# Deferring the channel sums of the first quarter's layer norm after the attention output projection, with retuned pacing and engine choice

A Trainium2 kernel in Tile, reviewed for correctness before it was run.

## The reference

~~~python
import math
import jax, jax.numpy as jnp
from jax import lax
import numpy as np
D_MODEL = 1024
BATCH = 1
SEQ = 1024
DEPTH = 2
DEC_BATCH = 1
DEC_SEQ = 32
PAST_LEN = 256
CHUNK = 64
N_A_LAYERS = DEPTH // 2
N_B_LAYERS = DEPTH - N_A_LAYERS
M_HEADS = 8
M_DV = D_MODEL // M_HEADS
M_DK = M_DV // 2
A_SPLITS = (M_HEADS * M_DK, 2 * M_HEADS * M_DK, 2 * M_HEADS * M_DK + M_HEADS * M_DV,
            2 * M_HEADS * M_DK + 2 * M_HEADS * M_DV, 2 * M_HEADS * M_DK + 2 * M_HEADS * M_DV + M_HEADS)
A_PROJ = 2 * M_HEADS * M_DK + 2 * M_HEADS * M_DV + 2 * M_HEADS
WINDOW = 128
WIN_CHUNKS = WINDOW // CHUNK
N_Q_HEADS = 16
N_KV_HEADS = 2
HEAD_DIM = 64
GROUP = N_Q_HEADS // N_KV_HEADS
D_ATT = N_Q_HEADS * HEAD_DIM
D_FF = ((8 * D_MODEL // 3 + 255) // 256) * 256
DEEPNORM_ALPHA = (2 * DEPTH) ** 0.25
DEEPNORM_BETA = (8 * DEPTH) ** -0.25
LN_EPS = 1e-5
HEAD_NORM_EPS = 1e-6
kernel_name = "yoco_mlstm_swa_sink_alibi_deepnorm_step"
F32 = jnp.float32
def layer_norm(x, g, b):
    xf = x.astype(F32)
    mu = jnp.mean(xf, -1, keepdims=True)
    var = jnp.mean(jnp.square(xf - mu), -1, keepdims=True)
    return ((xf - mu) * lax.rsqrt(var + LN_EPS) * g.astype(F32) + b.astype(F32)).astype(x.dtype)
def swiglu(x, w_gu, w_down):
    g, u = jnp.split(x @ w_gu, 2, axis=-1)
    return (jax.nn.silu(g) * u) @ w_down
def mlstm_chunk(q, k, v, ig, lf, C0, n0, m0):
    L = q.shape[2]
    b = jnp.cumsum(lf, axis=-1)
    causal = jnp.tril(jnp.ones((L, L), bool))
    log_d = jnp.where(causal, b[..., :, None] - b[..., None, :] + ig[..., None, :], -jnp.inf)
    inter = b + m0[..., None]
    m = jnp.maximum(inter, jnp.max(log_d, -1))
    d = jnp.exp(log_d - m[..., None])
    w_inter = jnp.exp(inter - m)
    qk = jnp.einsum('bhtd,bhsd->bhts', q, k) * d
    num = w_inter[..., None] * jnp.einsum('bhtd,bhde->bhte', q, C0) + jnp.einsum('bhts,bhse->bhte', qk, v)
    den = w_inter * jnp.einsum('bhtd,bhd->bht', q, n0) + jnp.sum(qk, -1)
    h = num / jnp.maximum(jnp.abs(den), jnp.exp(-m))[..., None]
    m_new = m[..., -1]
    w_end = jnp.exp(b[..., -1:] - b + ig - m_new[..., None])
    decay = jnp.exp(inter[..., -1] - m_new)
    C_new = decay[..., None, None] * C0 + jnp.einsum('bhs,bhsd,bhse->bhde', w_end, k, v)
    n_new = decay[..., None] * n0 + jnp.einsum('bhs,bhsd->bhd', w_end, k)
    return h, C_new, n_new, m_new
def mlstm_mixer(x, w_in, b_gate, g_norm, w_out, C0, n0, m0):
    B, T, _ = x.shape
    H = M_HEADS
    q, k, v, o, ig, fg = jnp.split(x @ w_in, A_SPLITS, axis=-1)
    heads = lambda a, dd: a.reshape(B, T, H, dd).transpose(0, 2, 1, 3).astype(F32)
    q = heads(q, M_DK)
    k = heads(k, M_DK) * (M_DK ** -0.5)
    v = heads(v, M_DV)
    gates = jnp.concatenate([ig, fg], -1).astype(F32) + b_gate.astype(F32)
    ig = gates[..., :H].transpose(0, 2, 1)
    lf = jax.nn.log_sigmoid(gates[..., H:]).transpose(0, 2, 1)
    L = min(CHUNK, T)
    nc = T // L
    def to_chunks(a):
        return jnp.moveaxis(a.reshape(a.shape[:2] + (nc, L) + a.shape[3:]), 2, 0)
    def step(carry, xs):
        C, n, m = carry
        h, C, n, m = mlstm_chunk(*xs, C, n, m)
        return (C, n, m), h
    (C, n, m), h = lax.scan(step, (C0.astype(F32), n0.astype(F32), m0.astype(F32)),
                            (to_chunks(q), to_chunks(k), to_chunks(v), to_chunks(ig), to_chunks(lf)))
    h = jnp.moveaxis(h, 0, 2).reshape(B, H, T, M_DV).transpose(0, 2, 1, 3)
    h = h * lax.rsqrt(jnp.mean(h * h, -1, keepdims=True) + HEAD_NORM_EPS)
    h = h.reshape(B, T, H * M_DV) * g_norm.astype(F32) * jax.nn.sigmoid(o.astype(F32))
    return h.astype(x.dtype) @ w_out, C, n, m
def alibi_slopes():
    return jnp.exp2(-8.0 * jnp.arange(1, N_Q_HEADS + 1, dtype=F32) / N_Q_HEADS)
def sink_attention(q, k, v, sinks, bias):
    s = jnp.einsum('bcqhgd,bckhd->bchgqk', q, k).astype(F32) * (HEAD_DIM ** -0.5) + bias
    sk = sinks.astype(F32).reshape(N_KV_HEADS, GROUP)[:, :, None, None]
    mx = jnp.maximum(jnp.max(s, -1, keepdims=True), sk)
    p = jnp.exp(s - mx)
    p = p / (jnp.sum(p, -1, keepdims=True) + jnp.exp(sk - mx))
    return jnp.einsum('bchgqk,bckhd->bcqhgd', p.astype(v.dtype), v)
def swa_prompt(x, k, v, w_q, sinks, w_out, slopes):
    B, T, _ = x.shape
    nc = T // CHUNK
    wk = WINDOW + CHUNK
    q = (x @ w_q).reshape(B, nc, CHUNK, N_KV_HEADS, GROUP, HEAD_DIM)
    pad = ((0, 0), (WINDOW, 0), (0, 0), (0, 0))
    kc = jnp.pad(k, pad).reshape(B, nc + WIN_CHUNKS, CHUNK, N_KV_HEADS, HEAD_DIM)
    vc = jnp.pad(v, pad).reshape(B, nc + WIN_CHUNKS, CHUNK, N_KV_HEADS, HEAD_DIM)
    kw = jnp.concatenate([kc[:, j:j + nc] for j in range(WIN_CHUNKS + 1)], axis=2)
    vw = jnp.concatenate([vc[:, j:j + nc] for j in range(WIN_CHUNKS + 1)], axis=2)
    dist = jnp.arange(CHUNK)[:, None] - jnp.arange(wk)[None, :] + WINDOW
    alibi = -slopes.reshape(N_KV_HEADS, GROUP, 1, 1) * jnp.abs(dist).astype(F32)
    key_pos = jnp.arange(nc)[:, None] * CHUNK - WINDOW + jnp.arange(wk)[None, :]
    bias = jnp.where((key_pos >= 0)[:, None, None, None, :], alibi[None], -jnp.inf)[None]
    o = sink_attention(q, kw, vw, sinks, bias)
    return o.reshape(B, T, D_ATT) @ w_out
def swa_sample(x, k_cache, v_cache, k, v, w_q, sinks, w_out, slopes):
    B, T, _ = x.shape
    W = k_cache.shape[1]
    q = (x @ w_q).reshape(B, 1, T, N_KV_HEADS, GROUP, HEAD_DIM)
    kw = jnp.concatenate([k_cache.astype(k.dtype), k], axis=1)[:, None]
    vw = jnp.concatenate([v_cache.astype(v.dtype), v], axis=1)[:, None]
    dist = jnp.arange(T)[:, None] - jnp.arange(W + T)[None, :] + W
    bias = (-slopes.reshape(N_KV_HEADS, GROUP, 1, 1) * jnp.abs(dist).astype(F32))[None, None]
    o = sink_attention(q, kw, vw, sinks, bias)
    return o.reshape(B, T, D_ATT) @ w_out
def trunk(x, C0s, n0s, m0s, k_cache, v_cache, w_in_a, b_gate_a, g_norm_a, w_out_a, w_kv,
          w_q_b, sinks_b, w_out_b, w_gu, w_down, ln_g, ln_b):
    slopes = alibi_slopes()
    Cs, ns, ms = [], [], []
    k_sh = v_sh = None
    for layer in range(DEPTH):
        if layer < N_A_LAYERS:
            mix, C, n, m = mlstm_mixer(x, w_in_a[layer], b_gate_a[layer], g_norm_a[layer], w_out_a[layer],
                                       C0s[layer], n0s[layer], m0s[layer])
            Cs.append(C)
            ns.append(n)
            ms.append(m)
        else:
            if layer == N_A_LAYERS:
                B, T, _ = x.shape
                kv = (x @ w_kv).reshape(B, T, 2, N_KV_HEADS, HEAD_DIM)
                k_sh, v_sh = kv[:, :, 0], kv[:, :, 1]
            j = layer - N_A_LAYERS
            if k_cache is None:
                mix = swa_prompt(x, k_sh, v_sh, w_q_b[j], sinks_b[j], w_out_b[j], slopes)
            else:
                mix = swa_sample(x, k_cache, v_cache, k_sh, v_sh, w_q_b[j], sinks_b[j], w_out_b[j], slopes)
        x = layer_norm(DEEPNORM_ALPHA * x + mix, ln_g[layer, 0], ln_b[layer, 0])
        x = layer_norm(DEEPNORM_ALPHA * x + swiglu(x, w_gu[layer], w_down[layer]), ln_g[layer, 1], ln_b[layer, 1])
    return x, jnp.stack(Cs), jnp.stack(ns), jnp.stack(ms), k_sh, v_sh
def setup_inputs(seed: int = 0) -> dict:
    key = jax.random.key(seed)
    ks = jax.random.split(key, 24)
    nrm = lambda k, shape, scale: jax.random.normal(k, shape, F32) * scale
    win_rows = min(WINDOW, PAST_LEN)
    b_i = nrm(ks[9], (N_A_LAYERS, M_HEADS), 0.1)
    b_f = jnp.linspace(3.0, 6.0, M_HEADS, dtype=F32)[None, :] + nrm(ks[10], (N_A_LAYERS, M_HEADS), 0.1)
    return {
        "x_prompt": nrm(ks[0], (BATCH, SEQ, D_MODEL), 1.0),
        "x_sample": nrm(ks[1], (DEC_BATCH, DEC_SEQ, D_MODEL), 1.0),
        "state_C": nrm(ks[2], (N_A_LAYERS, DEC_BATCH, M_HEADS, M_DK, M_DV), 0.1),
        "state_n": nrm(ks[3], (N_A_LAYERS, DEC_BATCH, M_HEADS, M_DK), 0.3),
        "state_m": nrm(ks[4], (N_A_LAYERS, DEC_BATCH, M_HEADS), 1.0),
        "cache_k": nrm(ks[5], (DEC_BATCH, win_rows, N_KV_HEADS, HEAD_DIM), 1.0),
        "cache_v": nrm(ks[6], (DEC_BATCH, win_rows, N_KV_HEADS, HEAD_DIM), 1.0),
        "w_in_a": nrm(ks[7], (N_A_LAYERS, D_MODEL, A_PROJ), D_MODEL ** -0.5),
        "b_gate_a": jnp.concatenate([b_i, b_f], axis=-1),
        "g_norm_a": 1.0 + nrm(ks[11], (N_A_LAYERS, M_HEADS * M_DV), 0.02),
        "w_out_a": nrm(ks[12], (N_A_LAYERS, M_HEADS * M_DV, D_MODEL), DEEPNORM_BETA * (M_HEADS * M_DV) ** -0.5),
        "w_kv": nrm(ks[13], (D_MODEL, 2 * N_KV_HEADS * HEAD_DIM), D_MODEL ** -0.5),
        "w_q_b": nrm(ks[14], (N_B_LAYERS, D_MODEL, D_ATT), D_MODEL ** -0.5),
        "sinks_b": nrm(ks[15], (N_B_LAYERS, N_Q_HEADS), 0.5),
        "w_out_b": nrm(ks[16], (N_B_LAYERS, D_ATT, D_MODEL), DEEPNORM_BETA * D_ATT ** -0.5),
        "w_gu": nrm(ks[17], (DEPTH, D_MODEL, 2 * D_FF), D_MODEL ** -0.5),
        "w_down": nrm(ks[18], (DEPTH, D_FF, D_MODEL), DEEPNORM_BETA * D_FF ** -0.5),
        "ln_g": 1.0 + nrm(ks[19], (DEPTH, 2, D_MODEL), 0.02),
        "ln_b": nrm(ks[20], (DEPTH, 2, D_MODEL), 0.02),
    }
def reference(x_prompt, x_sample, state_C, state_n, state_m, cache_k, cache_v, w_in_a, b_gate_a, g_norm_a,
              w_out_a, w_kv, w_q_b, sinks_b, w_out_b, w_gu, w_down, ln_g, ln_b):
    B = x_prompt.shape[0]
    C0 = jnp.zeros((N_A_LAYERS, B, M_HEADS, M_DK, M_DV), F32)
    n0 = jnp.zeros((N_A_LAYERS, B, M_HEADS, M_DK), F32)
    m0 = jnp.zeros((N_A_LAYERS, B, M_HEADS), F32)
    y_prompt, p_C, p_n, p_m, p_k, p_v = trunk(x_prompt, C0, n0, m0, None, None, w_in_a, b_gate_a, g_norm_a,
                                              w_out_a, w_kv, w_q_b, sinks_b, w_out_b, w_gu, w_down, ln_g, ln_b)
    y_sample, s_C, s_n, s_m, s_k, s_v = trunk(x_sample, state_C, state_n, state_m, cache_k, cache_v, w_in_a,
                                              b_gate_a, g_norm_a, w_out_a, w_kv, w_q_b, sinks_b, w_out_b,
                                              w_gu, w_down, ln_g, ln_b)
    rows = min(WINDOW, x_prompt.shape[1])
    return (y_prompt, y_sample, p_C, p_n, p_m, p_k[:, -rows:], p_v[:, -rows:], s_C, s_n, s_m, s_k, s_v)
_drawn_inputs = setup_inputs
def setup_inputs(seed=0):
    import zlib
    import numpy as np
    out = dict(_drawn_inputs(seed))
    spreads = {}
    factors = {'g_norm_a': 69.336, 'sinks_b': 8.0, 'cache_k': 2.677}
    for name, (base, spread) in spreads.items():
        noise = np.random.default_rng([zlib.crc32(name.encode()), seed]).standard_normal(out[name].shape)
        drawn = base * np.exp(spread * noise) if base else spread * noise
        out[name] = __import__('jax').numpy.asarray(drawn.astype(out[name].dtype))
    for name, factor in factors.items():
        out[name] = (out[name] * factor).astype(out[name].dtype)
    return out
~~~

## The kernel before

This version passed the check below.

Parts that the change does not touch are left out, as marked.

~~~python
from contextlib import ExitStack
import numpy as np
import concourse.bass as bass
import concourse.tile as tile
from concourse import mybir
from concourse._compat import with_exitstack
F32 = mybir.dt.float32
F32R = mybir.dt.float32r
AF = mybir.ActivationFunctionType
ALU = mybir.AluOpType
PSUM = bass.MemoryType.PSUM
DRAM = bass.MemoryType.DRAM
P = 128
D = 1024
KT = D // P
SEQ = 1024
DEC = 32
T = SEQ + DEC
DEPTH = 2
HEADS = 8
PAIRS = HEADS // 2
DK = 64
DV = 128
QH = 16
HD = 64
LC = 64
WK = 3 * LC
EARLY = 3
D_FF = 2816
FT = D_FF // P
BLOCKS = ((0, 1), (2, 3), (4, 5), (6, 7), (8, 9, 10))
FIRST, TAIL = 2, 4
VISITS = [(0, i) for i in range(FIRST)] + [(1, i) for i in reversed(range(FIRST))]
ALPHA = float((2 * DEPTH) ** 0.25)
LN_EPS = 1e-5
HEAD_NORM_EPS = 1e-6
NEG = -1e30
NG = 2 * HEADS
WD = D + 4 * NG
RAW = 4
SLOTS = 5
GAP_M = (0.6, 1.666, 1.519, 1.5)
GAP_A = (0.43, 0.45)
FEED_W = 1.7
FEED = 2.0
LN_PACE = (
    ((4.0, 1.2, 1.0, 3.6, 1.0, 1.4, 0.9), (3.8, 0.7, 0.8, 4.2, 0.8, 1.4, 1.0)),
    ((4.2, 0.9, 1.1, 4.4, 1.0, 1.4, 0.8), (4.2, 0.7, 0.9, 4.2, 0.8, 1.4, 0.8)),
)
LN_LAG = {(1, 2): 1.0, (1, 3): -1.6, (2, 0): 3.5, (2, 1): 1.5}
LN_WAIT = {(2, 0): 4.0}
RUSH = (3.2, 0.8, 0.6, 2.8, 0.8, 1.0, 0.6)
GRP = ((0, 384), (384, 384), (768, 288))
N4 = T // 4
HALF = T // 2
CH = [(c, c * P, P if c < 8 else DEC, c // 3, (c % 3) * P) for c in range(9)]
class Weave:
    def __init__(self):
        self.tasks = []
        self.feed = None
    def launch(self, gen):
        t = [gen, 0.0]
        self.tasks.append(t)
        return t
    def tick(self, us):
        if self.feed:
            self.feed(us)
        for t in list(self.tasks):
            t[1] -= us
            while t in self.tasks and t[1] <= 0.0:
                self._step(t)
    def _step(self, t):
        try:
            t[1] += next(t[0])
        except StopIteration:
            self.tasks.remove(t)
    def drain(self, t, until=None):
        while t in self.tasks and not (until and until()):
            t[1] = 0.0
            self._step(t)
def pipeline(seq, stages, order=None):
    n = [0] * len(stages)
    total = len(seq)
    def can(i):
        return n[i] < total and (i == 0 or n[i] < n[i - 1]) and stages[i][1](*seq[n[i]])
    while n[-1] < total:
        moved = False
        for i in order or range(len(stages)):
            work, _, lag, pause = stages[i]
            if not can(i) or (i + 1 < len(stages) and n[i] - n[i + 1] > stages[i + 1][2]):
# ... lines 91 to 101 left out
class Weights:
    FACTORS = ("a1", "a2", "b2", "s2", "s1", "s3", "s4")
    def __init__(self, nc, pool, units, pairs, on_vector, on_gpsimd):
        self.nc, self.pool, self.units = nc, pool, units
        self.on_vector, self.on_gpsimd = on_vector, on_gpsimd
        self.nload = self.njob = 0
        self.raw, self.parts, self.home, self.live = {}, {}, {}, set()
        self.jobs, self.last = [], {}
        self.wait, self.ahead, self.pause = 0.0, False, FEED_W
        self.depth = RAW - 1
# ... lines 112 to 115 left out
        while u < len(units):
            if u in pairs:
                self.jobs += [(u, f) for f in self.FACTORS]
                self.last[u] = self.last[u + 1] = len(self.jobs) - 1
                u += 2
            else:
                self.jobs += [(u, 0), (u, 1)]
                self.last[u] = len(self.jobs) - 1
                u += 1
    def load_to(self, i):
        while self.nload <= i and self.nload < len(self.units):
# ... lines 127 to 132 left out
            r = self.pool.tile([P, WD], F32, name=f"wr{u}", tag="wr", bufs=RAW)
# ... lines 134 to 175 left out
    def _next(self):
# ... lines 177 to 194 left out
        else:
# ... lines 196 to 201 left out
            hi = at.tile([P, WD // 2], F32R, name=f"wh{u}_{f}", tag="wh" + tag, bufs=bufs)[:, :w]
            lo = at.tile([P, WD // 2], F32R, name=f"wl{u}_{f}", tag="wl" + tag, bufs=bufs)[:, :w]
# ... lines 204 to 206 left out
        else:
            if key in self.on_gpsimd:
                self.nc.gpsimd.tensor_copy(hi, r)
            else:
                self.nc.scalar.copy(hi, r)
            eng = self.nc.vector if key in self.on_vector else self.nc.gpsimd
            eng.tensor_sub(lo, r, hi.bitcast(F32))
        self.parts[key] = (hi, lo)
# ... lines 215 to 227 left out
    def split_to(self, i):
        while i < len(self.units) and self.njob <= self.last[i] and self._next():
            pass
    def get(self, u):
# ... lines 232 to 248 left out
def kernel_body(ctx: ExitStack, tc: tile.TileContext, A, O):
# ... lines 250 to 252 left out
    ENG = {"p": nc.gpsimd, "v": nc.vector}
    uid = [0]
    def pool(name, space=None, side=None):
# ... lines 256 to 260 left out
        return tc.tile_pool(name=name, bufs=1, reuse_waits="tile", **kw)
    def new(p, tag, shape, dt=F32, bufs=1):
        uid[0] += 1
        return p.tile(list(shape), dt, name=f"{tag}_{uid[0]}", tag=tag, bufs=bufs)
    base = ctx.enter_context(pool("base"))
    psd = ctx.enter_context(pool("psd", PSUM))
    dram = ctx.enter_context(tc.tile_pool(name="scr", bufs=1, space=DRAM))
    units, on_vector, pairs = [], set(), set()
    def add(name, idx):
        units.append(A[name][idx] if idx is not None else A[name])
# ... lines 271 to 273 left out
        add(name, idx + 1)
        pairs.add(u)
        return u
    U_Q, U_K, U_V = [], [], []
    for j in range(PAIRS):
        U_Q.append(add("wqk", 2 * j))
        U_K.append(add("wqk", 2 * j + 1))
        v = ("wv", 2 * j - 2) if j else ("wvg", 0)
        U_V.append((add(*v), add(v[0], v[1] + 1)))
    U_O = [add("wo", m) for m in range(8)]
    U_OUT_A = [[add("wout_a", m) for m in range(8)]] * 2
    U_UP, U_DN = [], []
    def add_ffn(layer):
        up, dn = {}, []
        for c, i in VISITS:
            held = up.get((i, 1 - c)) if i == FIRST - 1 else None
            up[i, c] = held or [add("gu", 2 * (layer * FT + i) + k) for k in range(2)]
        for i in range(FIRST, FT):
            up[i] = add_pair("gu", 2 * (layer * FT + i))
        for b in range(TAIL):
            dn.append([add_pair("dn", 4 * (layer * TAIL + b) + 2 * j) for j in range(2)])
        dn.append([add("dnt", KT * layer + m) for m in range(KT)])
        on_vector.update((u, f) for i in range(FIRST) for c in range(2) for u in up[i, c] for f in range(2))
        U_UP.append(up)
        U_DN.append(dn)
    add_ffn(0)
    U_KV, U_QB, U_OUT_B = [], [[], []], [[], []]
    for b in (0, 4):
        U_KV.append([add("wkv", u) for u in range(2)])
        U_QB[0] += [add("wqb", u) for u in range(b, b + 4)]
    for jp in range(QH // 4):
        U_QB[1] += [add("wqb", 2 * jp + i) for i in range(2)]
        if 0 < jp <= EARLY:
            U_OUT_B[0].append(add("wout_b", jp - 1))
    U_OUT_B[0] += [add("wout_b", u) for u in range(EARLY, 8)]
    U_OUT_B[1] += [add("wout_b", u) for u in range(8)]
    add_ffn(1)
    on_vector.update((u, f) for u in U_O + U_OUT_A[0] for f in range(2))
    on_vector.update((u, f) for u in U_OUT_B[1][2:] for f in range(2))
    on_vector.update((u, f) for u in U_Q[:1] for f in range(2))
    on_vector.update((u, f) for u in U_OUT_B[1][:2] for f in range(2))
    on_vector.update((u, 0) for u in U_OUT_B[0][EARLY:])
    W = Weights(nc, base, units, pairs, on_vector, {(u, 1) for u in U_OUT_B[0][EARLY:]})
    BEFORE = [("wkv", i) for i in range(2)] + [("wqb", i) for i in range(8)] + [("wout_b", i) for i in range(EARLY)]
    for us in (*U_KV, *U_QB, U_OUT_B[0][:EARLY]):
        name = {2: "wkv", 8: "wqb", EARLY: "wout_b"}[len(us)]
        W.ready.update((u, BEFORE.index((name, i))) for i, u in enumerate(us))
    W.early = {up[i] for up in U_UP for i in range(FIRST, FT)}
    wv.feed = W.feed
    ident = base.tile([P, P], F32, name="ident")
    onesm = base.tile([P, P], F32, name="onesm")
    lng = base.tile([P, 4, KT], F32, name="lng")
    lnb = base.tile([P, 4, KT], F32, name="lnb")
    nsink = base.tile([P, QH // 2], F32, name="nsink")
    eps_ln = base.tile([P, 1], F32, name="eps_ln")
    eps_hn = base.tile([P, 1], F32, name="eps_hn")
    nc.gpsimd.memset(onesm[:], 1.0 / D)
    nc.gpsimd.memset(eps_ln[:], LN_EPS)
    nc.gpsimd.memset(eps_hn[:], HEAD_NORM_EPS)
    ACT = base.tile([P, KT, T], F32, name="act")
    SX = base.tile([P, 2, KT, T], F32R, name="sx")
    def views(t):
        return [[t[:, k, t0 : t0 + n] for t0, n in GRP] for k in range(KT)]
    act, sxh, sxl = views(ACT), views(SX[:, 0]), views(SX[:, 1])
    act_g = [ACT[:, :, t0 : t0 + n] for t0, n in GRP]
    scr = dram.tile([P, KT, T], F32, name="scrx")
    W.halves = dram.tile([P, len(BEFORE), 2, 2, D // 2], F32, name="halves")
    OPS = ("x11", "x21", "t2", "t4", "t1", "t3", "x22")
    hs = {o: dram.tile([P, FT // 2, 2, 2, N4], F32, name=f"hs_{o}") for o in (*OPS, "x12")}
    psx = [None, None]
    def dense_psum(bufs):
        psx[0] = ExitStack()
        psx[1] = psx[0].enter_context(pool("psd", PSUM)), bufs
    dense_psum(3)
    def gemm(out, lhs, rhs, start=True, stop=True, again=False):
        kw = {"skip_group_check": True} if again else {}
        start, stop = start and not again, stop or again
        last = len(lhs) - 1
        us = 3 * (max(out.shape[-1], 256) / 2400.0 + 0.003)
        for k, ((ah, al), (bh, bl)) in enumerate(zip(lhs, rhs)):
            nc.tensor.matmul(out, ah, bh, start=start and k == 0, stop=False, **kw)
            nc.tensor.matmul(out, ah, bl, start=False, stop=False, **kw)
            nc.tensor.matmul(out, al, bh, start=False, stop=stop and k == last, **kw)
            wv.tick(us)
    def psbank():
# ... lines 359 to 378 left out
    QUARTERS = [(group(g), (g % 2, slice(0, N4))) for g in range(4)]
    squared, added = set(), set()
    def ln_task(z_, lps, grp, li, last, final):
        cols, (c, zs) = grp
        w = cols.stop - cols.start
        rush = final and grp is QUARTERS[2]
        y = RUSH if rush else LN_PACE[li & 1][last]
        acc = z_[:, 0:2, c, zs]
        sq = [acc] + [z_[:, 2 + 2 * i : 4 + 2 * i, c, zs] for i in range(3)]
# ... lines 388 to 391 left out
        def s2(i, kk):
            return SX[:, i, 2 * kk : 2 * kk + 2, cols]
        yield y[0] + LN_WAIT.get((li, cols.start // N4), 0.0)
        pm = new(lps, "ln", [P, 512], bufs=3 if li & 1 else 2)[:, :w]
        nc.tensor.matmul(pm, onesm[:], acc[:, 0, :], start=True, stop=True)
        yield y[1]
        for s in range(n + 2):
# ... lines 399 to 402 left out
            if s >= 3:
                (nc.gpsimd if rush or li & 1 and not (last or s & 1) else nc.vector).tensor_add(acc, acc, sq[s - 2])
            yield y[2]
        if not rush:
# ... lines 407 to 425 left out
        if rush:
            yield from finish_rush(z2, rs, lng[:, li], lnb[:, li], cols, y[6])
            return
        for s in range(n + 3):
# ... lines 430 to 432 left out
            if 0 <= kk < n:
                for k in (2 * kk, 2 * kk + 1):
                    z, gk, bk = ACT[:, k, cols], lng[:, li, k : k + 1], lnb[:, li, k : k + 1]
                    if li & 1 and last and k & 1:
                        nc.vector.tensor_scalar(z, z, gk, bk, op0=ALU.mult, op1=ALU.add)
                    else:
                        nc.scalar.activation(z, z, AF.Identity, scale=gk, bias=bk)
            kk = s - 2
            if 0 <= kk < n:
                if final:
                    nc.sync.dma_start(O["y"][:, 2 * kk : 2 * kk + 2, cols], z2(kk))
                else:
# ... lines 445 to 447 left out
            kk = s - 3
            if kk >= 0 and not final:
                eng = nc.gpsimd if kk & li & 1 and not last else nc.vector
                eng.tensor_sub(s2(1, kk), z2(kk), s2(0, kk).bitcast(F32))
            yield y[6]
# ... lines 453 to 468 left out
    class LastNorm:
# ... lines 470 to 483 left out
        def product(self, i, ps):
# ... lines 485 to 493 left out
            if i == 1:
                nc.vector.tensor_add(self.buf(10), self.z(0), self.z(1))
                self.task = wv.launch(self.run())
        def run(self):
            acc, sq = self.buf(0, 2), [self.buf(2 + 2 * i, 2) for i in range(3)]
            yield 1.2
# ... lines 500 to 529 left out
        def end(self, ps):
            acc, q, q6, q7, d2, var, rs, r2 = (self.buf(i) for i in (0, 2, 6, 5, 10, 7, 8, 9))
            li = self.li
            pm, pv = self.bank(), self.bank()
            last = KT - 1
            nc.vector.tensor_sub(self.z(last), self.z(last), ps)
            nc.scalar.activation(q7, self.z(last), AF.Square)
            for out, terms in ((pm, (acc, self.z(last - 1), self.z(last))), (pv, (q, q6, q7))):
                for i, t in enumerate(terms):
                    nc.tensor.matmul(out, onesm[:], t, start=i == 0, stop=i == 2)
# ... lines 540 to 546 left out
                z = self.z(2 * p, 2)
                nc.vector.tensor_sub(z, z, pm.unsqueeze(1).broadcast_to([P, 2, self.w]))
            for p in range(2):
                shift(p)
            nc.vector.scalar_tensor_tensor(var, pv, eps_ln[:], d2, op0=ALU.add, op1=ALU.subtract)
            nc.scalar.activation(rs, var, AF.Ln)
            nc.scalar.activation(rs, rs, AF.Exp, scale=-0.5)
            nc.scalar.activation(r2, rs, AF.Square, scale=0.5 ** 0.5)
            shifted(3)
            for p in range(2, 4):
                shift(p)
            nc.vector.tensor_mul(r2, var, r2)
            nc.vector.scalar_tensor_tensor(rs, r2, 1.5, rs, op0=ALU.subtract, op1=ALU.mult)
            for p in range(KT // 2):
                z2 = self.z(2 * p, 2)
                nc.vector.tensor_mul(z2, z2, rs.unsqueeze(1).broadcast_to([P, 2, self.w]))
                for k in (2 * p, 2 * p + 1):
                    z, gk, bk = self.z(k), lng[:, li, k : k + 1], lnb[:, li, k : k + 1]
                    if k & 1 and p > 1:
                        nc.vector.tensor_scalar(z, z, gk, bk, op0=ALU.mult, op1=ALU.add)
                    else:
                        nc.scalar.activation(z, z, AF.Identity, scale=gk, bias=bk)
                nc.sync.dma_start(O["y"][:, 2 * p : 2 * p + 2, self.cols], z2)
    def norm_tail(li, run, box, final=False):
        tasks = []
        for g, (cols, (c, zs)) in enumerate(QUARTERS):
            def after(order, i):
                if i in (3, 5, 7):
                    if i == 3 and g > 1:
                        wv.drain(tasks[g - 2])
                    acc = box[0].z[:, 0:2, c, zs]
                    pair = [ACT[:, order[j] : order[j] + 2, cols] for j in (i - 1, 0)]
                    nc.vector.tensor_add(acc, acc if i > 3 else pair[1], pair[0])
                if i == KT - 1:
                    nc.vector.tensor_add(acc[:, 0], acc[:, 0], acc[:, 1])
            if final and g == 3:
                wv.drain(tasks[1])
                run(g, cols, None, LastNorm(box[0].z, box[0].lnps, QUARTERS[g], li, tasks[2]))
                break
            run(g, cols, after)
            if g == 0 and li & 1:
                nc.scalar.preload_act_table_set("natural_log_exp_and_others")
            last = g >= 3
            tasks.append(wv.launch(ln_task(box[0].z, box[0].lnps, QUARTERS[g], li, last, final)))
            box[0].norms = tasks
        return tasks
    ea = ExitStack()
    pa = ea.enter_context(pool("pa"))
    psa = ea.enter_context(pool("psa", PSUM))
    nc.scalar.preload_act_table_set("natural_log_exp_and_others")
    W.spare = pa
    eg = ExitStack()
    gp = eg.enter_context(pool("gates", side="right"))
    warm = new(psa, "T", [P, 512], bufs=2)
    for _ in range(12):
        nc.tensor.matmul(warm[:, :P], onesm[:], onesm[:], start=True, stop=True)
    for g, (t0, n) in enumerate(GRP):
        if g == 0:
            W.load_to(0)
            for k in range(KT):
                nc.sync.dma_start(act[k][g][:], A["x"][:, k, t0 : t0 + n])
            W.load_to(1)
        else:
            for k in range(0, KT, 2):
                nc.sync.dma_start(act_g[g][:, k : k + 2], A["x"][:, k : k + 2, t0 : t0 + n])
        if g == 2:
            W.load_to(2)
        if g == 0:
            gbias = pa.tile([40, 1], F32, name="gbias")
            sm0 = pa.tile([HEADS, 1], F32, name="sm0")
            nc.sync.dma_start(gbias[0:8], A["b_gate"][0:8])
            nc.sync.dma_start(gbias[32:40], A["b_gate"][8:16])
            nc.sync.dma_start(sm0[:], A["state_m"])
            gt = gp.tile([P, 9, NG], F32, name="gt")
            smask = gp.tile([HEADS, 384], F32, name="smask")
            sel = gp.tile([HEADS, PAIRS, P], F32, name="sel")
            cmask = pa.tile([P, P], F32, name="cmask")
            nc.sync.dma_start(smask[:], A["smask"])
            nc.sync.dma_start(ident[:], A["ident"])
    W.split_to(0)
    for g in range(3):
        for k in range(KT):
            split_act(k, g)
# ... lines 630 to 637 left out
    gnorm = pa.tile([P, KT], F32, name="gnorm")
    nc.sync.dma_start(gnorm[:], A["gnorm"])
    nc.vector.tensor_scalar_mul(gnorm[:], gnorm[:], -1.0)
    cols = [pa.tile([P, 3, 96], F32, name=f"cols{g}") for g in range(3)]
    dcol = pa.tile([P, PAIRS, 9], F32, name="dcol")
    dec = pa.tile([HEADS, 9], F32, name="dec")
    scr_m = [dram.tile([HEADS, n], F32, name=f"scrm{g}") for g, (_, n) in enumerate(GRP)]
    scr_w = [dram.tile([HEADS, n], F32, name=f"scrw{g}") for g, (_, n) in enumerate(GRP)]
# ... lines 646 to 654 left out
    def proj_q(j, g):
        t0, n = GRP[g]
        ps = project(U_Q[j], g)
        nc.scalar.copy(qT[j][:, t0 : t0 + n], ps)
    def proj_k(j, g):
        t0, n = GRP[g]
        ps = project(U_K[j], g)
        nc.vector.tensor_scalar_mul(kT[j][:, t0 : t0 + n], ps, DK ** -0.5)
    def proj_v(j):
# ... lines 664 to 697 left out
    def gates(g):
# ... lines 699 to 737 left out
        if late:
            yield from gate_columns(*late.pop())
        gg = g3[0:8, :n]
        nc.vector.tensor_sub(gg, ig, b)
# ... lines 742 to 775 left out
    def gate_task():
        for g in range(3):
            while mst["v"] < 3 * g + 3:
                yield 0.5
            yield 1.0
            yield from gates(g)
        yield 4.4
        yield from gate_columns(*late.pop())
        pd = new(psa, "T", [P, 512], bufs=2)
        for j in range(PAIRS):
            nc.tensor.matmul(pd[:, 9 * j : 9 * j + 9], sel[:, j, :], dec[:], start=True, stop=True)
        nc.vector.tensor_copy(dcol[:], pd[:, : 9 * PAIRS].rearrange("p (j c) -> p j c", j=PAIRS))
    xs = pa.tile([P, KT, 2 * DEC], F32R, name="xs")
# ... lines 789 to 793 left out
    qz = [pa.tile([P, 2, P], F32, name=f"qz{i}") for i in range(3)]
    qwz = [pa.tile([P, 2, P], F32, name=f"qwz{i}") for i in range(3)]
# ... lines 796 to 798 left out
    wide = {tag: pa.tile([P, 2, n], F32, name=tag) for tag, n in (("p8", P), ("k8", DK), ("h8", DV))}
    for t in wide.values():
        nc.gpsimd.memset(t[:], 0.0)
    def mlstm(gap):
        S = {}
# ... lines 804 to 851 left out
        def values(j, c):
            _, c0, L, g, off = CH[c]
            s = S[j, c]
            C = state.get((j, c))
# ... lines 856 to 901 left out
        def place(j, c):
# ... lines 903 to 909 left out
            if "out" in s:
                k, Cn = "p" if c == 7 else "s", s["out"]
                nc.sync.dma_start(O[k + "_C"][2 * DK * j : 2 * DK * (j + 1), :], Cn[:, :DV])
                nc.sync.dma_start(O[k + "_n"][2 * DK * j : 2 * DK * (j + 1), :], Cn[:, DV : DV + 1])
        def first(j, c):
            if c == 0:
                start(j)
            fetch(j, c)
        def last(j, c):
            place(j, c)
            mst["done"] += c == 8
        yield from pipeline(
            [(j, c) for j in range(PAIRS) for c in range(9)],
            [
                (first, lambda j, c: True, 0, 0),
                (pre, lambda j, c: mst["go"] and mst["ready"] > j, 1, 0),
                (scores, lambda j, c: True, 1, gap),
                (values, lambda j, c: mst["v"] > 9 * j + c, 1, gap),
                (last, lambda j, c: True, 1, gap),
            ],
        )
    def begin():
# ... lines 932 to 935 left out
        for f in range(2):
            home = [new(pa2, f"oh{i}", [P, D // 2], F32R, bufs=2)[:] for i in range(2)]
            W.home.update({(u, f): home for u in [*U_Q[2:], U_O[0]]})
        task = wv.launch(mlstm(GAP_M))
        wv.launch(go())
    def go():
        yield 5.0
        mst["go"] = True
    task = gtask = None
    for j in range(PAIRS):
# ... lines 946 to 948 left out
        if j:
            for g in range(3):
                proj_q(j, g)
            W.done(U_Q[j])
            for g in range(3):
                proj_k(j, g)
            W.done(U_K[j])
        else:
            for g in range(3):
# ... lines 958 to 960 left out
                if g == 2:
                    W.done(U_Q[j])
                    W.split_to(U_V[0][1])
                proj_k(j, g)
            W.done(U_K[j])
            gtask = wv.launch(gate_task())
            W.ahead = True
            W.depth = RAW
# ... lines 969 to 973 left out
    def proj_o(m, g, release):
# ... lines 975 to 980 left out
        def gate():
# ... lines 982 to 991 left out
            gated.add((m, g))
        return wv.launch(gate())
    class Mixer(ExitStack):
        def __init__(self, closing, us):
# ... lines 996 to 1001 left out
            self.z = new(self.zx.enter_context(pool("z", side="right")), "z", [P, 13, 2, N4])
            self.lnps = self.enter_context(pool("lnps", PSUM, side="right"))
            self.made, self.plain, self.left = [], [False, False], 0
            for i, u in zip((0, 4, 1, 5, 2, 3), us):
                for f in range(2):
                    W.home[u, f] = [self.E[:, h, 2 * i + f, : D // 2] for h in range(2)]
    def seven(E):
        H = KT // 2
# ... lines 1010 to 1013 left out
        X = {"x11": natural(0, 0), "x21": natural(H, 0), "x22": natural(H, 1), "t1": natural(0, 1)}
        X.update((o, extra(i)) for i, o in enumerate(("t2", "t3", "t4")))
        return X
    def sums(lx, li, c, bufs, pause):
        X, H = seven(lx.E), KT // 2
# ... lines 1019 to 1063 left out
    gn = base.tile([P, KT], F32, name="gn")
# ... lines 1065 to 1071 left out
    WHOLE = [(g, range(KT)) for g in range(3)]
# ... lines 1073 to 1090 left out
    owed = [0]
    parts = wv.launch(
        mixed_parts(A["x"], lambda g: owed[0] > g, lambda k, g: (k, g) in gated, (1.6, 1.4, 1.4))
    )
    for g in range(3):
        for m in range(6, 8):
            proj_o(m, g, False)
            if g == 2:
                W.done(U_O[m])
        owed[0] += 1
    W.pause = FEED_W
    def out_tile(u, m, cols):
        ps = psbank()[:, :N4]
        gemm(ps, wcols(u), [(SX[:, 0, k, cols], SX[:, 1, k, cols]) for k in range(KT)])
        z = ACT[:, m, cols]
        nc.vector.scalar_tensor_tensor(z, z, ALPHA, ps, op0=ALU.mult, op1=ALU.add)
    def mixer_out(us, li, lx, opening=None, before=None, made=0):
        box = [lx]
        def run(g, cols, after):
            if before:
                before(g)
            if g == 3:
                lx = box[0]
                lx.sums = ExitStack()
                su = lx.sums.enter_context(pool("sums"))
                bufs = [new(su, f"su{i}", [P, 2, N4])[:] for i in range(2)]
                wv.drain(lx.norms[1])
                lx.comb = wv.launch(sums(lx, li, 0, bufs, 2.4))
            order = [6, 7, *range(6)] if g == 3 and not opening else list(range(KT))
            for i, m in enumerate(order):
                if not g and m < made:
                    continue
                u = us[g > 0][m]
                W.get(u)
                if g < 2:
                    W.split_to(us[g][min(m + 2, KT - 1)])
                out_tile(u, m, cols)
                if g == 3 or u not in us[1]:
                    W.done(u)
                if g == 3 and (u, 0) in W.home:
                    box[0].left += 1
                if box[0]:
                    after(order, i)
            if not box[0]:
                box[0] = opening()
                for i in range(KT):
                    after(order, i)
        return norm_tail(li, run, box), box[0]
    def split_before():
        ex = ExitStack()
        p = ex.enter_context(pool("before"))
        raws = [new(p, f"wraw{i}", [P, D // 2]) for i in range(2)]
        hi = new(p, "whi", [P, D // 2], F32R)
        todo = [(i, f) for i in range(len(BEFORE)) for f in range(2)]
        def load(n):
            i, f = todo[n]
            name, idx = BEFORE[i]
            nc.sync.dma_start(raws[n % 2][:], A[name][idx][:, f * (D // 2) : (f + 1) * (D // 2)])
        load(0)
        yield 4.0
        for n, (i, f) in enumerate(todo):
            yield 3.0
            if n + 1 < len(todo):
                load(n + 1)
            yield 2.0
            r = raws[n % 2][:]
            nc.scalar.copy(hi[:], r)
            yield 1.5
            nc.vector.tensor_sub(r.bitcast(F32R), r, hi[:].bitcast(F32))
            yield 1.8
            for k, t in enumerate((hi[:].bitcast(F32), r)):
                nc.sync.dma_start(W.halves[:, i, f, k, :], t)
            W.stored.add((i, f))
            yield 3.7
        ex.close()
    def ffn(layer, li, tasks, lx, final):
        Z, E = lx.z, lx.E
        up, dn = U_UP[layer], U_DN[layer]
        H = KT // 2
        AB = slice(0, 2)
        px = ExitStack()
        def bank(tag):
            return new(px.pool[tag], tag, [P, 2, 512], bufs=2)[:, :, :N4]
        X = seven(E)
        extras = ("t2", "t3", "t4")
        def tiles(t):
# ... lines 1177 to 1181 left out
        def alloc():
            while not free:
                wv.drain(staging[0], lambda: free)
                if staging[0] not in wv.tasks:
                    staging.pop(0)
            return free.pop(0)
        def buf(i):
            return Z[:, i, :, :]
        def stage(p):
            (s11, s12), (s21, s22) = (kept.pop(2 * p + i) for i in range(2))
            m = buf(6)
            pause = 5.2
            def put(o, s, eng, last=False):
                i = 7 + 2 * turn[0]
                turn[0] ^= 1
# ... lines 1197 to 1199 left out
                nc.sync.dma_start(hs[o][:, p], Z[:, i : i + 2, :, :])
                if last:
                    free.append(s)
            if p in BLOCKS[TAIL]:
# ... lines 1204 to 1245 left out
        def up_tile(i, behind=None):
# ... lines 1247 to 1264 left out
            if i > FIRST and not i % 2:
                staging.append(wv.launch(stage(i // 2 - 1)))
            b = bank("B")
            mul(b, "a2", "x21")
# ... lines 1269 to 1292 left out
            def rest():
# ... lines 1294 to 1297 left out
                yield 0.5
            tail.append(wv.launch(rest()))
        for t in tasks[:3]:
            wv.drain(t)
        combs = [lx.comb]
        for c, i in VISITS:
            if (c, i) == (1, FIRST - 1):
                wv.drain(tasks[3])
                combs.append(wv.launch(sums(lx, li - 1, 1, [Z[:, i : i + 2, 1, :] for i in (7, 9)], 2.2)))
            up_plain(i, c)
            lx.plain[c] = (c, i) in (VISITS[FIRST - 1], VISITS[-1])
# ... lines 1309 to 1312 left out
        def summed(o):
            for c in range(2):
                wv.drain(combs[c], lambda: o != "t1" and lx.made.count((c, o)) == 2)
            if o == "t1":
                lx.sums.close()
                staging.append(wv.launch(stage(0)))
                if not layer:
                    splitting.append(wv.launch(split_before()))
        places = (
            [(o, k) for o in ("x11", "x21", "t1") for k in range(H)] + [("x22", 0), ("x22", 1)],
# ... lines 1323 to 1344 left out
        def behind(o):
# ... lines 1346 to 1350 left out
            if o == OPS[-1]:
                load_block(1)
                feeding.append(wv.launch(feed(FEED)))
        for i in range(FIRST, FT):
            last = i == FT - 1
            up_tile(i, behind if last else None)
        finish_tile()
        staging.append(wv.launch(stage(FT // 2 - 1)))
        cells = ACT[:].rearrange("p k (c h n) -> p k c h n", c=2, h=2)
        def down(b, j):
# ... lines 1361 to 1398 left out
        for b in range(TAIL):
            if b:
                if b < TAIL - 1:
                    load_block(b + 1)
                else:
                    while staging:
                        wv.drain(staging.pop())
                    load_tail()
                feeding.append(wv.launch(feed(FEED)))
            for j in range(2):
                down(b, j)
# ... lines 1410 to 1414 left out
        dense_psum(5)
        lx.lnps = lx.enter_context(pool("lnps", PSUM, side="right"))
        def run(g, cols, after, own=None):
            x = [(SX[:, 0, k, cols], SX[:, 1, k, cols]) for k in range(2 * len(BLOCKS[TAIL]))]
            for m in range(KT):
# ... lines 1420 to 1424 left out
                else:
                    z = ACT[:, m, cols]
                    nc.vector.tensor_add(z, z, ps)
                    after(range(KT), m)
                if cols.stop == T:
                    W.done(u)
        r = norm_tail(li, run, [lx], final)
        lx.ex.close()
        return r
    def parts_made(g):
        wv.drain(parts, lambda: nparts[0] > g)
    tasks, lx = mixer_out(U_OUT_A, 0, lx, None, lambda g: g < 3 and parts_made(g))
    tasks = ffn(0, 1, tasks, lx, False)
    eb = ExitStack()
    pb = eb.enter_context(pool("pb"))
    KC = T + P
    KH = [pb.tile([P, KC], F32R, name=f"KH{g}") for g in range(2)]
    KL = [pb.tile([P, KC], F32R, name=f"KL{g}") for g in range(2)]
    VR = pb.tile([P, 10, 2, 2, HD], F32R, name="VR")
    home = [pb.tile([P, D // 2], F32R, name=f"oh{i}")[:] for i in range(2)]
    W.home.update({(u, 1): home for u in U_QB[0][:1] + U_OUT_B[0][:EARLY] + U_OUT_B[0][EARLY + 1 :: 2]})
    flat = VR[:].rearrange("p c g a d -> p (c g a d)")
    n = D // 2
# ... lines 1448 to 1453 left out
    Q = {}
# ... lines 1455 to 1468 left out
    def k_group(g):
# ... lines 1470 to 1479 left out
        for c in cuts:
            spread.append(wv.launch(k_spread(*c)))
    def v_group(g):
        t0, n = GRP[g]
# ... lines 1484 to 1506 left out
    B, SB = {}, {}
# ... lines 1508 to 1526 left out
    W.pause = 1.3
    for t in tasks[:2]:
        wv.drain(t)
    keys_values(0)
# ... lines 1531 to 1533 left out
    W.pause = FEED_W
    wv.drain(tasks[2])
    keys_values(1)
    wv.drain(tasks[3])
    lx.close()
    lx.zx.close()
# ... lines 1540 to 1542 left out
    psS = [psb0.tile([P, 512], F32, name=f"psS{h}") for h in range(2)]
    ENDS = (1, 2 * WK + 2, 464)
# ... lines 1545 to 1549 left out
    VZ = [pb2.tile([P, 8 - i, 2 * HD], F32R, name=f"VZ{i}") for i in range(2)]
# ... lines 1551 to 1578 left out
    JG = [(jp, 0) for jp in range(4)] + [(jp, g) for jp in range(4) for g in ((2, 1) if jp < 3 else (1, 2))]
    QG = [(2 * jp + i, g) for jp, g in JG for i in range(2)]
# ... lines 1581 to 1586 left out
    def attention():
# ... lines 1588 to 1595 left out
        def scores(j, b):
# ... lines 1597 to 1618 left out
            for c, src, at, nk, _, w in parts(b):
                first = b != 0 and c == 0
                cols = slice(at - first, at + nk + (not first))
                sc = slice(src - first, src + nk + (not first))
                bc = slice(w - first, w + nk + (not first))
                nc.vector.tensor_tensor_reduce(
                    p[:rows, cols], ps[:rows, sc], bias[:rows, j % 2, bc], 1.0, 3e38,
# ... lines 1626 to 1630 left out
        def soft(j, b):
# ... lines 1632 to 1634 left out
            for c, _, at, nk, _, _ in parts(b):
                first = b != 0 and c == 0
                cols = slice(at - first, at + nk + (not first))
                nc.scalar.activation(
                    p[:rows, cols], p[:rows, cols], AF.Exp, bias=st[:rows, 0, c : c + 1], scale=-1.0,
# ... lines 1640 to 1714 left out
        yield 4.0
        yield from pipeline(
            [(2 * jp + i, 3 * g + b) for jp, g in JG for b in range(3) for i in range(2)],
            [
# ... lines 1719 to 1727 left out
    for t in spread:
        wv.drain(t)
    wv.launch(v_turn(0, 1.5))
    wv.launch(v_turn(1, 5.0))
    pace(GAP_A[0])
    task = wv.launch(attention())
    ast["ready"] = 4
    keys_values(2)
    wv.launch(v_turn(2, 2.5))
    for t in spread:
        wv.drain(t)
# ... lines 1739 to 1751 left out
    for n, (jp, g) in enumerate(JG):
# ... lines 1753 to 1758 left out
        for j in (2 * jp, 2 * jp + 1):
            q_group(j, g)
            wv.launch(q_made())
            if g != (1 if jp == 3 else 2):
                W.done(U_QB[g > 0][j])
        if n == 3:
            nparts[0] = 0
            parts = wv.launch(
                mixed_parts(
                    scr,
# ... lines 1769 to 1776 left out
        if g == 2 and jp:
            before(0)
            out_tile(U_OUT_B[0][jp - 1], jp - 1, QUARTERS[0][0])
            W.done(U_OUT_B[0][jp - 1])
    def finish():
        wv.drain(task)
        wv.drain(parts)
        return Mixer(eb.close, U_OUT_B[1][2:])
    tasks, lx = mixer_out(U_OUT_B, 2, None, finish, before, EARLY)
    ffn(1, 3, tasks, lx, True)
    while wv.tasks:
        wv.tick(0.25)
    lx.close()
# ... lines 1790 to 1809 left out
def _arrays(i):
# ... lines 1811 to 1844 left out
    c["sinks"] = np.tile(a["sinks_b"].reshape(QH // 2, 2).T, (P // 2, 1))
# ... lines 1846 to 1855 left out
_OUTS = {
# ... lines 1857 to 1868 left out
def kernel(**inputs):
    import concourse.bacc as bacc
    from concourse.bass_utils import run_bass_kernel_spmd
    nc = bacc.Bacc("TRN2", target_bir_lowering=False, num_devices=1, dynamic_dma_scratch_size=2048)
    arrays = {f"in_{n}": v for n, v in _arrays(inputs).items()}
    ins = {
        n[3:]: nc.dram_tensor(n, v.shape, mybir.dt.from_np(v.dtype), kind="ExternalInput").ap()
        for n, v in arrays.items()
    }
    outs = {n: nc.dram_tensor(f"out_{n}", s, F32, kind="ExternalOutput").ap() for n, s in _OUTS.items()}
# ... lines 1879 to 1900 left out
~~~

## The change

After the attention mixer opens its work area, the three partial sums that feed the first quarter's layer norm were issued on VectorE in one burst. The change moves them into a small paced generator, `summed_later`, chained in front of that quarter's `ln_task`, so the next quarter's projection can start evacuating PSUM sooner. The fixed 4.0 wait in `LN_WAIT` becomes zero because the sums now carry their own pauses. The low-half subtraction of the first key weight also moves from GpSimd to VectorE to shorten the opening.

~~~diff
--- before.py
+++ after.py
@@ -1,5 +1,6 @@
 from contextlib import ExitStack
+from itertools import chain
 import numpy as np
 import concourse.bass as bass
 import concourse.tile as tile
 from concourse import mybir
@@ -47,9 +48,9 @@
     ((4.0, 1.2, 1.0, 3.6, 1.0, 1.4, 0.9), (3.8, 0.7, 0.8, 4.2, 0.8, 1.4, 1.0)),
     ((4.2, 0.9, 1.1, 4.4, 1.0, 1.4, 0.8), (4.2, 0.7, 0.9, 4.2, 0.8, 1.4, 0.8)),
 )
 LN_LAG = {(1, 2): 1.0, (1, 3): -1.6, (2, 0): 3.5, (2, 1): 1.5}
-LN_WAIT = {(2, 0): 4.0}
+LN_WAIT = {(2, 0): 0.0}
 RUSH = (3.2, 0.8, 0.6, 2.8, 0.8, 1.0, 0.6)
 GRP = ((0, 384), (384, 384), (768, 288))
 N4 = T // 4
 HALF = T // 2
@@ -309,9 +310,9 @@
     U_OUT_B[1] += [add("wout_b", u) for u in range(8)]
     add_ffn(1)
     on_vector.update((u, f) for u in U_O + U_OUT_A[0] for f in range(2))
     on_vector.update((u, f) for u in U_OUT_B[1][2:] for f in range(2))
-    on_vector.update((u, f) for u in U_Q[:1] for f in range(2))
+    on_vector.update((u, f) for u in U_Q[:1] + U_K[:1] for f in range(2))
     on_vector.update((u, f) for u in U_OUT_B[1][:2] for f in range(2))
     on_vector.update((u, 0) for u in U_OUT_B[0][EARLY:])
     W = Weights(nc, base, units, pairs, on_vector, {(u, 1) for u in U_OUT_B[0][EARLY:]})
     BEFORE = [("wkv", i) for i in range(2)] + [("wqb", i) for i in range(8)] + [("wout_b", i) for i in range(EARLY)]
@@ -582,13 +583,14 @@
             if final and g == 3:
                 wv.drain(tasks[1])
                 run(g, cols, None, LastNorm(box[0].z, box[0].lnps, QUARTERS[g], li, tasks[2]))
                 break
-            run(g, cols, after)
+            first = run(g, cols, after)
             if g == 0 and li & 1:
                 nc.scalar.preload_act_table_set("natural_log_exp_and_others")
             last = g >= 3
-            tasks.append(wv.launch(ln_task(box[0].z, box[0].lnps, QUARTERS[g], li, last, final)))
+            norm = ln_task(box[0].z, box[0].lnps, QUARTERS[g], li, last, final)
+            tasks.append(wv.launch(chain(first, norm) if first else norm))
             box[0].norms = tasks
         return tasks
     ea = ExitStack()
     pa = ea.enter_context(pool("pa"))
@@ -1132,10 +1134,14 @@
                 if box[0]:
                     after(order, i)
             if not box[0]:
                 box[0] = opening()
-                for i in range(KT):
-                    after(order, i)
+                return summed_later(after, order)
+        def summed_later(after, order):
+            yield 1.4
+            for i in (3, 5, 7):
+                after(order, i)
+                yield 1.0
         return norm_tail(li, run, box), box[0]
     def split_before():
         ex = ExitStack()
         p = ex.enter_context(pool("before"))
~~~

## The check

The check is the build for the chip, then a run in the instruction-level simulator with its race detector on. The run must end, and the outputs must be finite and agree with the reference within bounds. The ways it can end:

A. it passes
B. a data race: two accesses to the same memory (SBUF, PSUM or DRAM) that nothing orders, a PSUM bank conflict among them
C. a semaphore race: a wait that different increments can meet, or an increment or clear that is not ordered with a wait and can change what the wait sees
D. deadlock or hang: instructions wait on each other for ever, whether the build finds the cycle, the simulator stops, or the run times out
E. NaN or inf turns up in an output or on the way
F. wrong values: finite, but they differ from the reference by more than the check allows
G. a read of memory that was never written or still holds another tile's data, or an access out of bounds
H. the build refuses the kernel: no space, an operand or instruction that the hardware rules do not allow, or a check of the builder such as low-precision accumulation
I. the chip stops the program with an error

## The review, before the run

**Generator mechanics: safe.** `run` stays a plain function, because the only new `yield`s are inside `summed_later`. It returns None on every other path, so `chain(first, norm) if first else norm` leaves the other norms alone. `Weave._step` calls `next(t[0])`, which works on a chain object, and `wv.drain` and the membership tests compare the task list, not the generator.

**`U_K[:1]` on VectorE: safe.** It changes only `eng` for `eng.tensor_sub(lo, r, hi.bitcast(F32))`. The tiles are the same, Tile orders the accesses, and no slot count changes.

**`LN_WAIT` at 0.0: safe alone.** It is an emission delay, not a synchronisation.

**Deferred `after`: least trust.** `norm_tail` defines `def after(order, i)` inside `for g, (cols, (c, zs)) in enumerate(QUARTERS)`. It reads `g`, `cols`, `c` and `zs` from the enclosing function and does not bind them as defaults. Before the change every call happened inside the matching `run(g, cols, after)`, so the late lookup did no harm.

Now `run(0, ...)` returns `summed_later(after, order)` without executing it. `wv.launch` only appends the task. The loop then rebinds `g=1`, `c=1` and `cols` to quarter 1 before anything can step the task. `before(1)` is not shown, but it too runs after the rebinding.

Trace with numbers for li=2:
- Each `gemm` step ticks 3*(264/2400+0.003) = 0.339 us, eight per output tile.
- The first tick of quarter 1 starts the chain, which yields 1.4.
- About four ticks later `after(order, 3)` runs, still inside tile 0 of quarter 1.
- `after(order, 5)` and `after(order, 7)` follow about three ticks apart, all by tile 1.
- All three calls see `c=1`. They write `z[:, 0:2, 1, zs]` from quarter 1's ACT columns, most of which the projection has not updated yet.

Quarter 1's accumulator recovers. Its own `after` at i=3 comes after four tiles, about 10.8 us in, and restarts with `acc if i > 3 else pair[1]`.

Quarter 0's accumulator `z[:, 0:2, 0, zs]` is written by nobody. `ln_task` received `QUARTERS[0]` as an argument, so it still uses c=0. After 1.4 + three pauses of 1.0, then `y[0]` = 4.0 plus 0.0, about 8.4 us in, it issues `nc.tensor.matmul(pm, onesm[:], acc[:, 0, :], ...)`. The squares that reuse `acc` as `sq[0]` come after that matmul. Quarter 2 would be the next writer of c=0, but its `after` drains `tasks[0]` first.

**What the read finds.** `finish` builds a new `Mixer`, whose `self.z` is a new tile in a new right-hand pool. The first mixer's z area was released by `lx.zx.close()`, so these bytes most likely still belong to that tile or another closed one, and the simulator refuses such a read. If the bytes were never written, the simulator refuses the read too. Finite wrong values would need the stale bytes to be accepted.

**Other orderings.** Mixer A passes a real `lx`, so `box[0]` is set, its sums stay synchronous and layer 0 is unaffected. Both `norm_tail` calls from `ffn` return None from their `run`. No new PSUM tile is requested. A race report is possible only if the stray read of reused space is also unordered against the earlier owner. There is no wait cycle, since `wv.drain(tasks[0])` can finish the chain.

Chances: A 3%, B 4%, C 1%, D 2%, E 8%, F 6%, G 73%, H 2%, I 1%.

Forecast: G

## The result

The version read memory that it had not written, or went out of bounds.

~~~text
RuntimeError: Attempt to read data for sbuf tensor z_1327_17451 (id: 1426) accessed memory that's potentially conflicting with
  - VZ1_14426 (line 1556, id: 1058)
~~~

## The repair

A later version passed the same check. Against the failing version:

~~~diff
--- before.py
+++ after.py
@@ -565,19 +565,19 @@
                     z, gk, bk = self.z(k), lng[:, li, k : k + 1], lnb[:, li, k : k + 1]
                     if k & 1 and p > 1:
                         nc.vector.tensor_scalar(z, z, gk, bk, op0=ALU.mult, op1=ALU.add)
                     else:
                         nc.scalar.activation(z, z, AF.Identity, scale=gk, bias=bk)
                 nc.sync.dma_start(O["y"][:, 2 * p : 2 * p + 2, self.cols], z2)
     def norm_tail(li, run, box, final=False):
         tasks = []
         for g, (cols, (c, zs)) in enumerate(QUARTERS):
-            def after(order, i):
+            def after(order, i, g=g, cols=cols, c=c, zs=zs):
                 if i in (3, 5, 7):
                     if i == 3 and g > 1:
                         wv.drain(tasks[g - 2])
                     acc = box[0].z[:, 0:2, c, zs]
                     pair = [ACT[:, order[j] : order[j] + 2, cols] for j in (i - 1, 0)]
                     nc.vector.tensor_add(acc, acc if i > 3 else pair[1], pair[0])
                 if i == KT - 1:
                     nc.vector.tensor_add(acc[:, 0], acc[:, 0], acc[:, 1])
             if final and g == 3:
~~~

## Why

**The fault.** `norm_tail` defines `def after(order, i)` inside `for g, (cols, (c, zs)) in enumerate(QUARTERS)`. The body uses `g`, `cols`, `c` and `zs`, but the function does not hold their values. It looks them up when it is called. As long as every call happened inside `run(g, cols, after)`, the lookup gave the matching quarter.

The change breaks that condition. For li=2 the mixer opens with no `lx`, so at the end of quarter 0 `run` executes `return summed_later(after, order)`. This creates a generator and runs none of it. `wv.launch(chain(first, norm) if first else norm)` appends it to the task list without stepping it. The loop then moves to quarter 1 and rebinds `g`, `c` and `cols`.

**Order of events, by the weave's own clock.** `N4` is 264, so one `gemm` step ticks 3*(264/2400+0.003) = 0.339. An output tile has eight steps.
- Tick 1 of quarter 1 starts the generator, which yields 1.4.
- `after(order, 3)` runs at tick 5, `after(order, 5)` at tick 8 and `after(order, 7)` at tick 11. These counts leave out any ticking in `before`, most of whose definition is omitted, but the binding is already quarter 1's in any case.
- With `c` equal to 1, all three write `z[:, 0:2, 1, zs]` from quarter 1's columns of `ACT`.
- `ln_task` received `QUARTERS[0]` as an argument, so its `acc` is `z_[:, 0:2, 0, zs]`. After a last pause of 1.0 and then `y[0]` = 4.0, it issues `nc.tensor.matmul(pm, onesm[:], acc[:, 0, :], start=True, stop=True)`.

No shown line has written those bytes of the new `z`. `finish` built this `z` as a fresh tile after attention. The message says that a read of `z_1327_17451` conflicts with `VZ1_14426`, which is an attention tile allocated from `pb2`. By this reading, the c=0 part of the accumulator still carried the ownership of `VZ1`, and the simulator refused the read.

Layer 0 escapes because `mixer_out(U_OUT_A, 0, lx, ...)` passes an existing `lx`. Its sums are then issued inside `run`.

**The repair.** One line does it: `def after(order, i, g=g, cols=cols, c=c, zs=zs):`. Default values are fixed when the function is defined, once per loop trip. The deferred calls therefore sum quarter 0's columns into `z[:, 0:2, 0, zs]`, before `ln_task` in the same chain reads them. Of `norm_tail`'s own names, `box` and `tasks` are left unbound. `box[0]` is set before the generator is made and no printed line of this call sets it again, and `tasks` is read only for `g > 1`, so late lookup of them is harmless here.

This cures the fault: the right data now reach the right accumulator, and the check passes. The repair leaves `summed_later`, the `chain`, `LN_WAIT` at 0.0 and the `U_K[:1]` engine choice untouched. The passing version still contains all of them, so none of them makes this check fail once the values are bound.

**Not settled.** The message names the tensor, not the instruction or the slice. The first matmul of quarter 0's `ln_task` is the earliest such read in the lines printed, but some lines of `ln_task` are left out.

## On a chip

Yes, by the code: the matmul would take whatever `z[:, 0, 0, zs]` holds, by the reading above bytes of the old `VZ1`, so quarter 0 would get a wrong mean and its columns of `y` would be wrong, most likely without any error. This rests on the code and the tool message; it was not run on a chip.

## The review in hindsight

The forecast was right, and so was the cause. The deciding step was to notice that `after` "reads `g`, `cols`, `c` and `zs` from the enclosing function and does not bind them as defaults". It was then set against `ln_task`, which receives `QUARTERS[0]` as an argument. The two use different quarters, so quarter 0's accumulator has a reader and no writer. The repair is exactly the missing binding.

One detail was left open. The review put the first mixer's `z` first as owner of the bytes, with "or another closed one" as the alternative. The tool names `VZ1`, which fits the alternative. The printed code allowed for it: `VZ = [pb2.tile(...)` comes after `lx.zx.close()`, so attention tiles could have taken over that space before `finish` built the new `Mixer`, though the side of `pb2` and the addresses of the pools are not shown. This did not affect the letter, because either owner leads to a refused read.

## What to carry to other kernels

When work that ran inside a Python loop is moved into a generator or callback that runs later, list every name its body takes from the loop and check that each is bound when the callback is defined or the generator is made, by a default or an argument. Here one half of a chained task held its quarter as an argument and the other half looked it up late, so the producer and the consumer addressed different slices of one tile. Tile orders the accesses that are issued; it does not supply a write that went to the wrong slice.
